# A change to a kernel

A Trainium2 kernel in raw Bass. Each change is traced through the code before it is run; then its result is given, and at the end why.

## The inputs

From the reference program:

~~~python
D_MODEL = 1024
BATCH = 1
SEQ = 512
DEPTH = 1
HEAD_DIM = 64
MIX_WIDTH = D_MODEL
RWKV_WIDTH = MIX_WIDTH // 2
FOX_WIDTH = MIX_WIDTH - RWKV_WIDTH
RWKV_HEADS = RWKV_WIDTH // HEAD_DIM
FOX_HEADS = FOX_WIDTH // HEAD_DIM
DECAY_LORA = 64
AAA_LORA = 64
GATE_LORA = 128
RWKV_IN = 3 * RWKV_WIDTH + DECAY_LORA + AAA_LORA + GATE_LORA
FOX_IN = 3 * FOX_WIDTH + FOX_HEADS
IN_WIDTH = RWKV_IN + FOX_IN
RWKV_SPLITS = [RWKV_WIDTH, 2 * RWKV_WIDTH, 3 * RWKV_WIDTH,
               3 * RWKV_WIDTH + DECAY_LORA, 3 * RWKV_WIDTH + DECAY_LORA + AAA_LORA]
FOX_SPLITS = [FOX_WIDTH, 2 * FOX_WIDTH, 3 * FOX_WIDTH]
Q_BLOCK = 128
N_EXPERTS = 32
TOP_K = 4
D_FF = D_MODEL
MOE_BLOCK = 128
SWIGLU_ALPHA = 1.702
SWIGLU_LIMIT = 7.0
RMS_EPS = 1e-5
RWKV_GN_EPS = 64e-5
kernel_name = "hymba_rwkv7_fox_moe_layer"
_drawn_inputs = setup_inputs
def setup_inputs(seed: int = 0) -> dict:
    key = jax.random.key(seed)
    ks = jax.random.split(key, 25)
    L = DEPTH
    f32 = jnp.float32
    def nrm(k, shape, scale):
        return scale * jax.random.normal(k, shape, f32)
    return {
        "x": jax.random.normal(ks[0], (BATCH, SEQ, D_MODEL), f32),
        "attn_norm_g": 1.0 + nrm(ks[1], (L, D_MODEL), 0.02),
        "w_in": nrm(ks[2], (L, D_MODEL, IN_WIDTH), D_MODEL ** -0.5),
        "rwkv_mu": jax.random.uniform(ks[3], (L, RWKV_IN), f32),
        "rwkv_w0": jax.random.uniform(ks[4], (L, RWKV_WIDTH), f32, -6.0, -0.5),
        "rwkv_w_up": nrm(ks[5], (L, DECAY_LORA, RWKV_WIDTH), 0.5 * DECAY_LORA ** -0.5),
        "rwkv_a0": nrm(ks[6], (L, RWKV_WIDTH), 0.5),
        "rwkv_a_up": nrm(ks[7], (L, AAA_LORA, RWKV_WIDTH), AAA_LORA ** -0.5),
        "rwkv_g_up": nrm(ks[8], (L, GATE_LORA, RWKV_WIDTH), GATE_LORA ** -0.5),
        "rwkv_k_k": 0.85 + nrm(ks[9], (L, RWKV_WIDTH), 0.02),
        "rwkv_k_a": 1.0 + nrm(ks[10], (L, RWKV_WIDTH), 0.02),
        "rwkv_r_k": nrm(ks[11], (L, RWKV_HEADS, HEAD_DIM), 0.1),
        "rwkv_ln_w": 1.0 + nrm(ks[12], (L, RWKV_WIDTH), 0.02),
        "rwkv_ln_b": nrm(ks[13], (L, RWKV_WIDTH), 0.01),
        "fox_f_bias": jax.random.uniform(ks[14], (L, FOX_HEADS), f32, 1.0, 4.0),
        "fox_out_g": 1.0 + nrm(ks[15], (L, FOX_WIDTH), 0.02),
        "w_out": nrm(ks[16], (L, MIX_WIDTH, D_MODEL), MIX_WIDTH ** -0.5),
        "ffn_norm_g": 1.0 + nrm(ks[17], (L, D_MODEL), 0.02),
        "router_w": nrm(ks[18], (L, D_MODEL, N_EXPERTS), D_MODEL ** -0.5),
        "router_b": nrm(ks[19], (L, N_EXPERTS), 0.01),
        "expert_w1": nrm(ks[20], (L, N_EXPERTS, D_MODEL, 2 * D_FF), D_MODEL ** -0.5),
        "expert_b1": nrm(ks[21], (L, N_EXPERTS, 2 * D_FF), 0.01),
        "expert_w2": nrm(ks[22], (L, N_EXPERTS, D_FF, D_MODEL), D_FF ** -0.5),
        "expert_b2": nrm(ks[23], (L, N_EXPERTS, D_MODEL), 0.01),
        "final_norm_g": 1.0 + nrm(ks[24], (D_MODEL,), 0.02),
    }
def setup_inputs(seed=0):
    import zlib
    import numpy as np
    out = dict(_drawn_inputs(seed))
    spreads = {}
    factors = {'rwkv_w_up': 2.772,
     'rwkv_k_k': 3.683,
     'rwkv_ln_w': 3.328,
     'rwkv_ln_b': 6.506,
     'expert_b1': 8.0,
     'expert_b2': 8.0,
     'final_norm_g': 2.852}
    for name, (base, spread) in spreads.items():
        noise = np.random.default_rng([zlib.crc32(name.encode()), seed]).standard_normal(out[name].shape)
        drawn = base * np.exp(spread * noise) if base else spread * noise
        out[name] = __import__('jax').numpy.asarray(drawn.astype(out[name].dtype))
    for name, factor in factors.items():
        out[name] = (out[name] * factor).astype(out[name].dtype)
    return out
~~~

## The kernel

This version passes the check below. Parts that the changes do not touch are left out, as marked.

~~~python
import concourse.bass as bass
from concourse import mybir
from contextlib import ExitStack
# ... lines 4 to 9 stand in the diff
    ALU = mybir.AluOpType
    ACT = mybir.ActivationFunctionType
    AX = mybir.AxisListType.X
    P = 128
    T, D = x.shape[1], x.shape[2]
    TT, KT = T // P, D // P
    H, N = r_k.shape[1], r_k.shape[2]
    HW = H * N
    JT = HW // P
    LORA = w_up.shape[1]
    C = P
    NC = T // C
    MID = C // 2
    FOX0 = 3 * HW + 2 * LORA + g_up.shape[1]
    E, F2 = router_w.shape[2], w1.shape[3]
    FT = F2 // 2 // P
    TOPK = 4
    NS = 96
    EXTRA = -(-T // NS) - 1
    NOVF = 22
    assert NOVF >= T * TOPK // NS and NOVF % 2 == 0
    NB = E + NOVF
# ... lines 32 to 47 stand in the diff
        xs = sb("xs", [P, TT, D])
        hT = sb("hT", [P, KT, T])
        AR = sb("AR", [P, JT, NC, 2 * C])
        BK = sb("BK", [P, JT, NC, 2 * C])
        qk = sb("qk", [P, 2, JT, T])
        shiftbuf = sb("shiftbuf", [P, 2, T + 1])
        def region(t2d, off, size):
            return t2d[:, off:off + size]
        slot_flat = [slots[:, s].rearrange("p k f -> p (k f)") for s in range(CH)]
        S4 = KT * CW
# ... lines 58 to 68 left out
        zrow = aT[:, 2:4, :].rearrange("p j t -> p (j t)")
# ... lines 70 to 105 left out
        ARf = AR[:, :, :, :].rearrange("p j c t -> p (j c t)")
        BKf = BK[:, :, :, :].rearrange("p j c t -> p (j c t)")
        hTf = hT[:, :, :].rearrange("p k t -> p (k t)")
        hrow = region(BKf, 0, 2 * D).rearrange("p (b d) -> p b d", b=2)
# ... lines 110 to 130 stand in the diff
                        ("rk", r_k), ("og", out_g), ("g2", ffn_norm_g)):
            n = 1
            for d in src.shape:
# ... lines 134 to 138 left out
        def vec(nm, j=None):
            a, n = VR[nm]
            return vecT[:, a:a + n] if j is None else vecT[:, a + j:a + j + 1]
        one_minus_ka = vecT[:, vrow:vrow + JT]
        lnw = sb("lnw", [P, HW])
# ... lines 144 to 155 stand in the diff
        stepm = sb("stepm", [P, OFF + T])
# ... lines 157 to 170 left out
        dend = sb("dend", [P, JT, NC])
# ... lines 172 to 178 stand in the diff
        iotaOi = sb("iotaOi", [P, NOVF], i32)
        tokid = sb("tokid", [P, TT], i32)
# ... lines 181 to 195 left out
        slotf = sb("slotf", [P, TT, TOPK])
        sloti = sb("sloti", [P, TT, TOPK], i32)
        ovexp = sb("ovexp", [P, NOVF])
# ... lines 199 to 205 stand in the diff
        bank_free = [sem(f"bank_free{b}") for b in range(8)]
        x_in = [sem(f"x_in{t}") for t in range(TT)]
        vec_in = sem("vec_in")
        bias_in = sem("bias_in")
# ... lines 210 to 250 left out
        slots_ready = sem("slots_ready")
        tables_ready = sem("tables_ready")
        zeros_stored = sem("zeros_stored")
        rows_zeroed = sem("rows_zeroed")
        tokens_stored = sem("tokens_stored")
        idx_in = sem("idx_in")
        h2_stored = [sem(f"h2_stored{t}") for t in range(TT)]
# ... lines 258 to 277 stand in the diff
        gfin_in = sem("gfin_in")
# ... lines 279 to 283 left out
        def put(name, b):
            plan[name] = (b, uses[b])
            uses[b] += 1
        U_ORDER = [12, 13, 14, 15, 0, 1, 2, 3, 4, 5, 6, 7, 8, 9, 10, 11, 16, 17, 18, 19, 20, 21]
        put(("vec",), 0)
# ... lines 289 to 296 stand in the diff
            put(name, nrot % 8)
# ... lines 298 to 310 left out
        for tt in range(TT):
# ... lines 312 to 370 left out
        for tt in range(TT):
            put(("pos", tt), tt % 2)
        def filled(eng, *name):
            b, n = plan[name]
            eng.wait_ge(bank_full[b], n + 1)
        def emptied(eng, *name):
            b, n = plan[name]
# ... lines 378 to 393 stand in the diff
                sp.dma_start(xs[:, tt, :], x[0, tt * P:(tt + 1) * P, :]).then_inc(x_in[tt], 16)
            w_in_v = w_in[0].rearrange("(k p) f -> p k f", p=P)
            for n, ch in enumerate(W_CHUNKS):
                if n >= 2:
                    filled(sp, "u", [m for m in U_ORDER if m // 4 == W_CHUNKS[n - 2]][-1])
                lo = ch * CW
                if ch == 5:
                    sp.dma_start(slots[:, n % 2, :, 0:256], w_in_v[:, :, lo:lo + 256]).then_inc(w_in_loaded[n % 2], 16)
                elif ch == 6:
                    sp.dma_start(slots[:, n % 2], w_in_v[:, :, lo - 256:lo + 256]).then_inc(w_in_loaded[n % 2], 16)
                else:
                    sp.dma_start(slots[:, n % 2], w_in_v[:, :, lo:lo + CW]).then_inc(w_in_loaded[n % 2], 16)
            w_out_v = w_out[0].rearrange("(k p) f -> p k f", p=P)
            for half in range(2):
                if half == 0:
                    filled(sp, "fv", TT - 1)
                else:
                    filled(sp, "XT", TT - 1, LEVELS - 1, 1)
# ... lines 412 to 438 stand in the diff
            for tt in range(TT):
                sp.wait_ge(out_stored[tt], 16)
        @block.gpsimd
        def _(pool):
            steps = [0]
            def step(ins):
                steps[0] += 1
                ins.then_inc(pool_step, 1)
                pool.wait_ge(pool_step, steps[0])
# ... lines 448 to 454 left out
            pool.sem_inc(consts_ready, 1)
# ... lines 456 to 458 left out
            step(nc.gpsimd.memset(blk[N:P, N:P], 1.0))
# ... lines 460 to 466 stand in the diff
            select(identb[:, :], [[-1, P]], ALU.not_equal, 1.0, 0, 1)
# ... lines 468 to 482 left out
            pool.sem_inc(consts_ready, 1)
# ... lines 484 to 486 left out
            step(nc.gpsimd.tensor_copy(iotaE[:, :], iotaEi[:, :]))
# ... lines 488 to 494 stand in the diff
                if kind == "X0" and st[2] == 1 or kind == "P" and st[3] == 1 and st[2] < LEVELS - 1:
# ... lines 496 to 520 left out
            for tt in range(TT):
                pool.wait_ge(slots_ready, tt + 1)
# ... lines 523 to 532 left out
            def gather(b, q, reused=True):
# ... lines 534 to 556 stand in the diff
                    pool.indirect_dma_start(
                        slots[:, tt, 2 * k:2 * k + 2, :].rearrange("p a f -> p (a f)"), None, expert_rows,
                        bass.IndirectOffsetOnAxis(ap=sloti[:, tt, k:k + 1], axis=0)).then_inc(gathered[tt], 16)
        def fox_rms(act, qb):
            act.wait_ge(fox_ms_ready, qb + 1)
            nc.scalar.activation(fst[:, :], fst[:, :], ACT.Sqrt, bias=eps[:, 0:1], scale=1.0 / N).then_inc(fox_rms_ready, 1)
        def fox_out_T(act, qb):
# ... lines 564 to 566 left out
            ins.then_inc(free_of(("foT", qb)), 1)
        @block.scalar
        def _(act):
            at = 0
            for src in (attn_norm_g, mu, w0, a0, k_k, k_a, None, out_g, ffn_norm_g):
                v = r_k[0].rearrange("h n -> (h n)") if src is None else src[0]
                n = v.shape[0] // P
# ... lines 574 to 581 stand in the diff
            act.dma_start(lnw[:, :], ln_w.to_broadcast([P, HW])).then_inc(small_in, 16)
            act.dma_start(lnb[:, :], ln_b.to_broadcast([P, HW])).then_inc(small_in, 16)
            act.dma_start(rw[:, :, :], router_w[0].rearrange("(k p) e -> p k e", p=P)).then_inc(small_in, 16)
            act.dma_start(rb[:, :], router_b.to_broadcast([P, E])).then_inc(small_in, 16)
            act.dma_start(fb[:, :], f_bias.to_broadcast([P, H])).then_inc(small_in, 16)
            steps = [0]
            def step(ins):
                steps[0] += 1
                ins.then_inc(act_step, 1)
                act.wait_ge(act_step, steps[0])
            def root_mean(tt, n, done):
                act.wait_ge(act_sq, n)
                nc.scalar.activation(ss[:, tt:tt + 1], ss[:, tt:tt + 1], ACT.Sqrt, bias=eps[:, 0:1], scale=1.0 / D)\
                    .then_inc(done, 1)
            act.wait_ge(consts_ready, 1)
            for tt in range(TT):
# ... lines 598 to 607 stand in the diff
            for m in U_ORDER:
                filled(act, "u", m)
                src = bank[plan[("u", m)][0]][:, :]
                if m < 14:
                    if nth >= 2:
                        act.wait_ge(mixed, nth - 1)
                    nc.scalar.copy(shiftbuf[:, nth % 2, 1:T + 1], src).then_inc(free_of(("u", m)), 1)
                    nth += 1
                elif m < 18:
                    nc.scalar.mul(qk[:, 0, m - 14, :], src, float(N) ** -0.5).then_inc(free_of(("u", m)), 1)
                else:
                    nc.scalar.copy(qk[:, 1, m - 18, :], src).then_inc(free_of(("u", m)), 1)
                if m == 13:
# ... lines 621 to 623 left out
                    act.sem_inc(lora_ready, 1)
                if m == 3:
                    act.wait_ge(rows_zeroed, 16 * NOVF)
                    for nm, dst, bias in (("z", decay_s, "w0"), ("a", aT, "a0")):
                        for j in range(JT):
                            filled(act, nm, j)
                            nc.scalar.activation(dst[:, j, :], bank[plan[(nm, j)][0]][:, :], ACT.Sigmoid,
                                                 bias=vec(bias, j)).then_inc(free_of((nm, j)), 1)
                if m == 11:
# ... lines 633 to 635 left out
                    for tt in range(TT):
                        filled(act, "g", tt)
                        nc.scalar.copy(G[:, tt, :], bank[plan[("g", tt)][0]][:, :]).then_inc(free_of(("g", tt)), 1)
# ... lines 639 to 673 left out
            for st in rwkv_stages:
# ... lines 675 to 707 left out
                elif kind == "Y":
                    act.wait_ge(gn_var_ready, tt + 1)
                    nc.scalar.activation(gst[:, 1, :], gst[:, 1, :], ACT.Sqrt, bias=eps[:, 1:2], scale=1.0 / N)\
# ... lines 711 to 740 stand in the diff
            npairs = act.value_load(pairs_i[0:1, 0:1], min_val=E // 2, max_val=NB // 2)
            with act.Fori(E // 2, NB // 2) as i:
# ... lines 743 to 748 stand in the diff
                nc.scalar.activation(junk, xs[:, tt, :], ACT.Square, accum_out=ss[:, tt:tt + 1]).then_inc(act_sq, 1)
                root_mean(tt, 2 * TT + tt + 1, normed)
        @block.tensor
        def _(pe):
            def begin(*name):
                b, n = plan[name]
                if n > 0:
                    pe.wait_ge(bank_free[b], n)
                return bank[b]
            def end(ins, *name):
                ins.then_inc(bank_full[plan[name][0]], 1)
# ... lines 760 to 763 left out
            for tt in range(TT):
                pe.wait_ge(hrow_ready, tt + 1)
                for half in range(2):
                    ps = begin("hT", tt, half)
                    for k in range(4):
# ... lines 769 to 786 stand in the diff
            pe.wait_ge(small_in, 16 * 8)
# ... lines 788 to 848 left out
            def scores(i):
                qb, h = units[i]
                j, lo = h // 2, (h % 2) * N
# ... lines 852 to 857 left out
                end(nc.tensor.matmul(ps[:, 0:keys], selh[:, h, :], c3[:, 0:keys], start=False, stop=True), "S", qb, h)
# ... lines 859 to 1061 left out
            def x_transposes(b, q, n):
                pe.wait_ge(xg_loaded[q], n * 16 + 16)
                pe.wait_ge(xt_free, b + 1)
                for k in range(KT):
# ... lines 1066 to 1101 stand in the diff
            with pe.Fori(0, E // 2) as i:
                for q in range(2):
                    block_work(i, q)
            npairs = pe.value_load(pairs_i[0:1, 0:1], min_val=E // 2, max_val=NB // 2)
# ... lines 1106 to 1110 left out
        def _(dve):
            steps = [0]
            def step(ins):
                steps[0] += 1
                ins.then_inc(dve_step, 1)
                dve.wait_ge(dve_step, steps[0])
# ... lines 1117 to 1151 left out
            def mix(nth, m):
# ... lines 1153 to 1155 left out
                if m < 8:
                    dst = (AR if m < 4 else BK)[:, m % 4, :, C:2 * C]
                    cur, prev = (v.rearrange("p (c t) -> p c t", t=C) for v in (cur, prev))
                else:
                    dst = vT[:, m - 8, :] if m < 12 else wa if m == 12 else gl
# ... lines 1161 to 1255 left out
            for st in rwkv_stages:
# ... lines 1257 to 1331 left out
                elif kind == "lg":
                    filled(dve, *st)
                    tensor_tensor(lg[:, tt, :], ps[:, 0:E], rb[:, :], ALU.add).then_inc(free_of(st), 1)
# ... lines 1335 to 1344 left out
            nc.vector.tensor_copy(cnt[:, :], bank[7][:, 0:E]).then_inc(free_of(("cnt",)), 1)
# ... lines 1346 to 1352 left out
            for tt in range(TT):
                filled(dve, "pos", tt)
                nc.vector.tensor_copy(pos[:, :], bank[plan[("pos", tt)][0]][:, 0:E]).then_inc(free_of(("pos", tt)), 1)
# ... lines 1356 to 1359 left out
                first, later, blkid = rt[:, 2, :], rt[:, 3, :], rt[:, 4, :]
                step(tensor_scalar(first, qd[:, :], 0.0, None, ALU.is_equal))
                step(nc.vector.scalar_tensor_tensor(later, qd[:, :], float(E - 1), ovf_base[:, :], ALU.add, ALU.add))
                step(tensor_tensor(blkid, iotaE[:, :], later, ALU.subtract))
                step(tensor_tensor(blkid, blkid, first, ALU.mult))
                step(tensor_tensor(blkid, blkid, later, ALU.add))
                step(tensor_tensor(blkid, blkid, qd[:, :], ALU.subtract))
# ... lines 1367 to 1373 stand in the diff
            step(nc.vector.tensor_copy(pairs_i[:, :], pairs_f[:, 1:2]))
            step(tensor_tensor(ovcmp[:, :, :], ovf_end[:, :].unsqueeze(1).to_broadcast([P, NOVF, E]),
                               iotaO[:, :].unsqueeze(2).to_broadcast([P, NOVF, E]), ALU.is_le))
# ... lines 1377 to 1379 left out
            dve.sem_inc(tables_ready, 1)
            for tt in range(TT):
# ... lines 1382 to 1423 stand in the diff
            npairs = dve.value_load(pairs_i[0:1, 0:1], min_val=E // 2, max_val=NB // 2)
            with dve.Fori(E // 2, NB // 2) as i:
                with dve.If(i < npairs):
# ... lines 1427 to 1430 left out
            for tt in range(TT):
# ... lines 1432 to 1436 left out
                dve.sem_inc(summed, 1)
# ... lines 1438 to 1447 left out
def kernel(**inputs):
# ... lines 1449 to 1454 left out
    for name in _INS:
        a = _np.ascontiguousarray(inputs[name])
        arrays[f"in_{name}_dram"] = a
        args.append(nc.dram_tensor(f"in_{name}_dram", a.shape, _mybir.dt.from_np(a.dtype), kind="ExternalInput").ap())
    for i, (shape, dtype) in enumerate(_OUTS):
        dt = _mybir.dt.from_np(_np.dtype(dtype))
        args.append(nc.dram_tensor(f"out_{i}_dram", shape, dt, kind="ExternalOutput").ap())
# ... lines 1462 to 1465 left out
~~~

## The check

Each version is built for the chip and then run in the instruction-level simulator with its race detector on. The run must end, and the outputs must be finite and agree with the reference within bounds. A version can fail by a data race, a semaphore race, a deadlock, NaN or inf, wrong values, a read of memory that it has not written, or a refusal by the build. The simulator fills memory that was never written with NaN and refuses most reads of bytes that still belong to an earlier tile.

## Change 1, to the kernel above

~~~diff
--- before.py
+++ after.py
@@ -4,6 +4,7 @@
 def hymba_layer(nc, x, attn_norm_g, w_in, mu, w0, w_up, a0, a_up, g_up, k_k, k_a, r_k, ln_w, ln_b,
                 f_bias, out_g, w_out, ffn_norm_g, router_w, router_b, w1, b1, w2, b2, final_norm_g, out):
     f32 = mybir.dt.float32
+    f32r = mybir.dt.float32r
     bf16 = mybir.dt.bfloat16
     i32 = mybir.dt.int32
     u32 = mybir.dt.uint32
@@ -32,16 +33,27 @@
     CH = 6
     CW = 512
     W1C = F2 // CW
+    UNITS = 2 * CH
+    RAW, HI, LO = 6, 4, 3
+    assert 2 * UNITS % RAW == 0 and 2 * UNITS % HI == 0 and 2 * UNITS % LO == 0
+    UNIT_OF = [(c, kh) for c in range(W1C) for kh in range(2)] + [(c, kh) for kh in range(2) for c in range(W1C, CH)]
+    ROWB = NB + 6
+    assert ROWB * NS % P == 0
     KAPPA = 0.6065306597126334
     LEVELS = 7
     RMS_EPS, GN_EPS = 1e-5, 64e-5
-    slot_tokens = nc.dram_tensor("slot_tokens", [(NB + 2) * NS, 1], i32).ap()
+    slot_tokens = nc.dram_tensor("slot_tokens", [ROWB * NS, 1], i32).ap()
     h2_rows = nc.dram_tensor("h2_rows", [T, D], f32).ap()
-    expert_rows = nc.dram_tensor("expert_rows", [NB * NS, D], f32).ap()
+    expert_rows = nc.dram_tensor("expert_rows", [(NB + 1) * NS, D], f32).ap()
     ctx = ExitStack()
     with ctx:
+        end_of = {}
         def sb(name, shape, dt=f32):
-            return ctx.enter_context(nc.sbuf_tensor(name, shape, dt))
+            tensor = ctx.enter_context(nc.sbuf_tensor(name, shape, dt))
+            end_of[name] = nc.sbuf_base
+            return tensor
+        def rounded(name, owner, owner_words, first_word, shape):
+            return nc.alloc_sbuf_tensor_at(name, shape, f32r, offset=end_of[owner] - 4 * (owner_words - first_word))
         def sem(name):
             return ctx.enter_context(nc.semaphore(name))
         slots = sb("slots", [P, CH, KT, CW])
@@ -110,21 +122,27 @@
         junk = region(ARf, 0, D)
         squares = region(BKf, 2 * D, D)
         xg = region(ARf, 0, 2 * D).rearrange("p (b d) -> p b d", b=2)
-        xT = region(ARf, 2048, 2 * KT * NS).rearrange("p (b k s) -> p b k s", b=2, k=KT)
-        hg = region(BKf, 0, 4 * NS).rearrange("p (b i s) -> p b i s", b=2, i=2)
-        hl = region(BKf, 384, 4 * NS).rearrange("p (b i s) -> p b i s", b=2, i=2)
-        hs = region(BKf, 768, 4 * NS).rearrange("p (b i s) -> p b i s", b=2, i=2)
-        hm = region(BKf, 1152, 4 * NS).rearrange("p (b i s) -> p b i s", b=2, i=2)
-        actT = region(BKf, 1536, 2 * FT * NS).rearrange("p (b f s) -> p b f s", b=2, f=FT)
-        oTs = region(BKf, 3072, 8 * NS).rearrange("p (b i s) -> p b i s", b=2, i=4)
+        xTf = region(ARf, 2 * D, KT * NS)
+        act = region(ARf, 2 * D + KT * NS, FT * P)
+        hg, hs, hl = (region(BKf, n * CW, CW).rearrange("p (b s) -> p b s", b=2) for n in range(3))
         ovcmp = region(BKf, 3072, NOVF * E).rearrange("p (o e) -> p o e", e=E)
         rt = region(BKf, 3072 + NOVF * E, 6 * E).rearrange("p (n e) -> p n e", e=E)
+        BW = JT * NC * 2 * C
+        x_hi, x_lo = (rounded(f"x_{nm}", "BK", BW, o, [P, KT, NS]) for nm, o in (("hi", 3 * CW), ("lo", 3 * CW + KT * NS)))
+        a_hi = rounded("a_hi", "BK", BW, 3072, [P, FT, NS])
+        sel = rounded("sel", "BK", BW, 3072 + FT * NS, [2 * E, 2, NS])
+        a_lo = rounded("a_lo", "hT", BW, 3 * D, [P, FT, NS])
+        b2r = rounded("b2r", "hT", BW, 2 * D, [2 * E, D])
+        b1r = rounded("b1r", "qk", BW, 2 * D, [2 * E, F2])
+        raw = [slots[:, 2 + r // 2, r % 2 * 4:r % 2 * 4 + 4, :] for r in range(RAW)]
+        w_hi = [rounded(f"hi{r}", "slots", CH * S4, r * S4 // 2, [P, KT // 2, CW]) for r in range(HI)]
+        w_lo = [rounded(f"lo{r}", "slots", CH * S4, (10 + r) * S4 // 2, [P, KT // 2, CW]) for r in range(2)]
+        w_lo.append(rounded("lo2", "qk", BW, 0, [P, KT // 2, CW]))
         onehot = region(qkf, 0, TT * TOPK * E).rearrange("p (t k e) -> p t k e", t=TT, e=E)
         ob = region(hTf, 0, 2 * D).rearrange("p (b d) -> p b d", b=2)
         gfin = region(hTf, 2048, D)
         outb = [region(hTf, 3072, D), region(hTf, 0, D)]
-        b1rows = region(slot_flat[5], 0, F2)
-        b2rows = region(slot_flat[5], F2, D)
+        biasrows = region(slot_flat[0], 0, F2 + D)
         VR = {}
         vrow = 0
         for nm, src in (("g1", attn_norm_g), ("mu", mu), ("w0", w0), ("a0", a0), ("kk", k_k), ("ka", k_a),
@@ -144,12 +162,9 @@
         lnb = sb("lnb", [P, HW])
         rw = sb("rw", [P, KT, E])
         rb = sb("rb", [P, E])
+        expert_row = sb("expert_row", [2 * E, E])
         fb = sb("fb", [P, H])
         wff = sb("wff", [P, KT, H])
-        b1T = sb("b1T", [P, 2 * FT, E])
-        b2T = sb("b2T", [P, KT, E])
-        b1c = sb("b1c", [P, 2, 2 * FT])
-        b2c = sb("b2c", [P, 2, KT])
         ident = sb("ident", [P, P])
         blk = sb("blk", [P, P])
         OFF = (TT - 1) * P
@@ -172,7 +187,7 @@
         mid = sb("mid", [P, JT, NC])
         bonus = sb("bonus", [P, TT, H])
         gst = sb("gst", [P, 3, H])
-        zero_i = sb("zero_i", [P, (NB + 2) * NS // P + 1], i32)
+        zero_i = sb("zero_i", [P, ROWB * NS // P], i32)
         iotaE = sb("iotaE", [P, E])
         iotaO = sb("iotaO", [P, NOVF])
         iotaEi = sb("iotaEi", [P, E], i32)
@@ -199,7 +214,7 @@
         blkexp = sb("blkexp", [P, NOVF], i32)
         pairs_f = sb("pairs_f", [P, 2])
         pairs_i = sb("pairs_i", [P, 1], i32)
-        idx_all = sb("idx_all", [NS, NB + 2], i32)
+        idx_all = sb("idx_all", [NS, ROWB], i32)
         idx = sb("idx", [NS, 2], i32)
         bank = [ctx.enter_context(nc.psum_tensor(f"bank{b}", [P, 512], f32)) for b in range(8)]
         bank_full = [sem(f"bank_full{b}") for b in range(8)]
@@ -258,20 +273,24 @@
         idx_copied = sem("idx_copied")
         waited = sem("waited")
         xg_loaded = [sem(f"xg_loaded{q}") for q in range(2)]
-        w_loaded = [sem(f"w_loaded{c}") for c in range(CH)]
+        raw_loaded = [sem(f"raw_loaded{r}") for r in range(RAW)]
+        hi_ready = sem("hi_ready")
+        lo_ready = [sem(f"lo_ready{n}") for n in range(2)]
+        unit_used = sem("unit_used")
+        bias_split = sem("bias_split")
         xt_full = sem("xt_full")
         xt_free = sem("xt_free")
-        hid_full = [sem(f"hid_full{p}") for p in range(2)]
+        x_hi_ready = sem("x_hi_ready")
+        x_lo_ready = sem("x_lo_ready")
+        sel_set = sem("sel_set")
         hid_free = [sem(f"hid_free{p}") for p in range(2)]
-        bias_ready = sem("bias_ready")
         glu_ready = sem("glu_ready")
         sig_ready = sem("sig_ready")
         lin_ready = sem("lin_ready")
-        swi_ready = sem("swi_ready")
         act_ready = sem("act_ready")
-        ot_full = [sem(f"ot_full{p}") for p in range(2)]
-        ot_free = [sem(f"ot_free{p}") for p in range(2)]
-        y_full = [sem(f"y_full{p}") for p in range(2)]
+        at_full = sem("at_full")
+        a_hi_ready = sem("a_hi_ready")
+        a_lo_ready = sem("a_lo_ready")
         y_free = [sem(f"y_free{p}") for p in range(2)]
         store_done = [sem(f"store_done{q}") for q in range(2)]
         gathered = [sem(f"gathered{t}") for t in range(TT)]
@@ -289,8 +308,6 @@
         for tt in range(TT):
             for half in range(2):
                 put(("hT", tt, half), (1 + 2 * tt + half) % 4)
-        put(("b1",), 4)
-        put(("b2",), 5)
         nrot = 0
         def rot(name):
             nonlocal nrot
@@ -378,16 +395,25 @@
             eng.wait_ge(bank_free[b], n + 1)
         def free_of(name):
             return bank_free[plan[name][0]]
-        def every_other(ap, s):
-            return ap.rearrange("p (f s) -> p f s", s=2)[:, :, s]
+        def by_gpsimd(n):
+            return n % 3 == 1
+        def low_part(i, n):
+            m = 2 * UNITS // 3 * i
+            if by_gpsimd(n):
+                return lo_ready[1], m + (n // 3 + 1 + RAW // 3)
+            return lo_ready[0], m * 2 + (n // 3 * 2 + 1 + (n % 3 == 2) + RAW // 3 * 2)
+        def wait_used(eng, i, n):
+            eng.wait_ge(unit_used, i * (2 * UNITS) + (n + 1 + HI))
         block = ctx.enter_context(nc.Block())
         W_CHUNKS = [3, 0, 1, 2, 4, 5, 6]
         W1_T = w1[0].rearrange("e (k p) f -> p e k f", p=P)
         W2_T = w2[0].rearrange("e (k p) f -> p e k f", p=P)
-        def load_expert_chunk(eng, e, c):
+        def load_unit(eng, e, n):
+            c, kh = UNIT_OF[n % UNITS]
             src, off = (W1_T, c * CW) if c < W1C else (W2_T, (c - W1C) * CW)
-            eng.dma_start(slots[:, c], src[:, bass.ds(e, 1), :, off:off + CW].rearrange("p a k f -> p (a k) f"))\
-               .then_inc(w_loaded[c], 16)
+            k = slice(kh * KT // 2, (kh + 1) * KT // 2)
+            eng.dma_start(raw[n % RAW], src[:, bass.ds(e, 1), k, off:off + CW].rearrange("p a k f -> p (a k) f"))\
+               .then_inc(raw_loaded[n % RAW], 16)
         @block.sync
         def _(sp):
             for tt in range(TT):
@@ -412,27 +438,29 @@
                 sp.dma_start(slots[:, half], w_out_v[:, :, half * CW:(half + 1) * CW]).then_inc(w_out_loaded[half], 16)
             filled(sp, "yT", TT - 1)
             emptied(sp, "Y", TT - 1)
-            for c in range(2, CH):
-                load_expert_chunk(sp, 0, c)
-            for c in range(2):
-                filled(sp, "o", TT - 1, c)
-                load_expert_chunk(sp, 0, c)
-            def next_expert(b, e):
-                for c in range(CH):
-                    if c < W1C:
-                        sp.wait_ge(hid_full[c % 2], b * 2 + (c // 2 - 1))
-                    else:
-                        sp.wait_ge(ot_full[c - W1C], b)
-                    load_expert_chunk(sp, e, c)
-            with sp.Fori(1, E) as b:
-                next_expert(b, b)
+            for n in range(RAW):
+                load_unit(sp, 0, n)
+            filled(sp, "o", TT - 1, 0)
+            for g in range(2):
+                sp.dma_start(biasrows[g * E:(g + 1) * E, 0:F2], b1[0]).then_inc(bias_in, 16)
+                sp.dma_start(biasrows[g * E:(g + 1) * E, F2:F2 + D], b2[0]).then_inc(bias_in, 16)
+            def next_units(i, q, e, first=0):
+                for u in range(first, UNITS):
+                    n = q * UNITS + u
+                    sp.wait_ge(*low_part(i, n - RAW))
+                    load_unit(sp, e, n)
+            next_units(0, 0, 0, RAW)
+            next_units(0, 1, 1)
+            with sp.Fori(1, E // 2) as i:
+                for q in range(2):
+                    next_units(i, q, i * 2 + q)
             sp.wait_ge(tables_ready, 1)
             npairs = sp.value_load(pairs_i[0:1, 0:1], min_val=E // 2, max_val=NB // 2)
             with sp.Fori(E // 2, NB // 2) as i:
                 with sp.If(i < npairs):
                     for q in range(2):
                         e = sp.value_load(blkexp[0:1, bass.ds(i * 2 + (q - E), 1)], min_val=0, max_val=E - 1)
-                        next_expert(i * 2 + q, e)
+                        next_units(i, q, e)
             for tt in range(TT):
                 sp.wait_ge(out_ready, tt + 1)
                 sp.dma_start(out[0, tt * P:(tt + 1) * P, :], outb[tt % 2]).then_inc(out_stored[tt], 16)
@@ -460,7 +488,7 @@
             pool.sem_inc(consts_ready, 1)
             step(nc.gpsimd.memset(zrow, 0.0))
             for o in range(NOVF):
-                pool.dma_start(expert_rows[(E + o) * NS:(E + o + 1) * NS, :], zrow[0:NS, :]).then_inc(rows_zeroed, 16)
+                pool.dma_start(expert_rows[(E + o + 1) * NS:(E + o + 2) * NS, :], zrow[0:NS, :]).then_inc(rows_zeroed, 16)
             step(nc.gpsimd.memset(stepm[:, :], 1.0))
             select(stepm[:, :], [[1, OFF + T]], ALU.is_ge, 0.0, -OFF, -1)
             step(nc.gpsimd.memset(identb[:, :], 0.0))
@@ -488,7 +516,7 @@
             step(nc.gpsimd.tensor_copy(iotaO[:, :], iotaOi[:, :]))
             step(nc.gpsimd.memset(zero_i[:, :], 0))
             pool.sem_inc(consts_ready, 1)
-            nrow = (NB + 2) * NS // P
+            nrow = ROWB * NS // P
             pool.dma_start(slot_tokens.rearrange("(p n) a -> p (n a)", p=P), zero_i[:, 0:nrow]).then_inc(zeros_stored, 16)
             for st in rwkv_stages:
                 kind, tt = st[0], st[1]
@@ -534,23 +562,37 @@
                 if reused:
                     pool.wait_ge(xt_full, b)
                     pool.sem_inc(waited, 1)
-                nc.gpsimd.tensor_copy(idx[:, q:q + 1], idx_all[:, bass.ds(b, 1)]).then_inc(idx_copied, 1)
+                nc.gpsimd.tensor_copy(idx[:, q:q + 1], idx_all[:, bass.ds(b + 1, 1)]).then_inc(idx_copied, 1)
                 pool.wait_ge(idx_copied, b + 1)
                 pool.sem_inc(waited, 1)
                 pool.indirect_dma_start(xg[0:NS, q, :], None, h2_rows,
                                         bass.IndirectOffsetOnAxis(ap=idx[:, q:q + 1], axis=0))\
                     .then_inc(xg_loaded[q], 16)
+            def low_parts(i, n):
+                wait_used(pool, i, n - LO)
+                pool.wait_ge(hi_ready, i * (2 * UNITS) + (n + 1))
+                nc.gpsimd.tensor_tensor(w_lo[n % LO][:, :, :], raw[n % RAW], w_hi[n % HI][:, :, :], ALU.subtract)\
+                    .then_inc(lo_ready[1], 1)
+            def block_work(i, q):
+                for u in range(UNITS):
+                    n = q * UNITS + u
+                    if by_gpsimd(n):
+                        low_parts(i, n)
+                    if u == 1:
+                        gather(i * 2 + (q + 1), 1 - q)
             gather(0, 0, False)
+            pool.sem_inc(lo_ready[1], RAW // 3)
+            pool.wait_ge(bias_split, 1)
             with pool.Fori(0, E // 2) as i:
-                gather(i * 2 + 1, 1)
-                gather(i * 2 + 2, 0)
+                for q in range(2):
+                    block_work(i, q)
             npairs = pool.value_load(pairs_i[0:1, 0:1], min_val=E // 2, max_val=NB // 2)
             with pool.Fori(E // 2, NB // 2) as i:
                 with pool.If(i < npairs):
-                    gather(i * 2 + 1, 1)
-                    gather(i * 2 + 2, 0)
+                    for q in range(2):
+                        block_work(i, q)
             for q in range(2):
-                pool.wait_ge(store_done[q], npairs * 16 + 16)
+                pool.wait_ge(store_done[q], npairs * 16 + (16 + 16 * q))
             pool.sem_inc(waited, 1)
             for tt in range(TT):
                 for k in range(TOPK):
@@ -574,8 +616,6 @@
                 act.dma_start(vec_rows[at:at + n, :], v.rearrange("(j p) -> j p", p=P)).then_inc(vec_in, 16)
                 at += n
             act.dma_start(wff[:, :, :], w_in[0, :, w_in.shape[2] - H:].rearrange("(k p) f -> p k f", p=P)).then_inc(ff_in, 16)
-            act.dma_start(b1rows[0:E, :], b1[0]).then_inc(bias_in, 16)
-            act.dma_start(b2rows[0:E, :], b2[0]).then_inc(bias_in, 16)
             act.dma_start(lora_up[0:LORA, :], w_up[0]).then_inc(small_in, 16)
             act.dma_start(lora_up[LORA:P, :], a_up[0]).then_inc(small_in, 16)
             act.dma_start(gup, g_up[0]).then_inc(small_in, 16)
@@ -598,10 +638,6 @@
                 act.wait_ge(x_in[tt], 16)
                 nc.scalar.activation(junk, xs[:, tt, :], ACT.Square, accum_out=ss[:, tt:tt + 1]).then_inc(act_sq, 1)
                 root_mean(tt, tt + 1, sumsq_ready)
-            filled(act, "b1")
-            nc.scalar.copy(b1T[:, :, :], bank[4][:, 0:2 * FT * E].rearrange("p (j e) -> p j e", e=E)).then_inc(free_of(("b1",)), 1)
-            filled(act, "b2")
-            nc.scalar.copy(b2T[:, :, :], bank[5][:, 0:KT * E].rearrange("p (j e) -> p j e", e=E)).then_inc(free_of(("b2",)), 1)
             act.wait_ge(vec_ready, 1)
             act.wait_ge(consts_ready, 3)
             nth = 0
@@ -711,30 +747,50 @@
                         .then_inc(gn_std_ready, 1)
                 elif kind == "yT":
                     move(st, hT[:, 0:JT, tt * P:(tt + 1) * P], ps.rearrange("p (j t) -> p j t", j=JT))
+            act.wait_ge(bias_in, 64)
+            act.wait_ge(tables_ready, 1)
+            nc.scalar.copy(b1r[:, :], biasrows[0:2 * E, 0:F2])
+            nc.scalar.copy(b2r[:, :], biasrows[0:2 * E, F2:F2 + D]).then_inc(bias_split, 1)
+            def high_part(i, n):
+                r = n % RAW
+                act.wait_ge(raw_loaded[r], i * (2 * UNITS // RAW * 16) + (n // RAW + 1) * 16)
+                wait_used(act, i, n - HI)
+                nc.scalar.copy(w_hi[n % HI][:, :, :], raw[r]).then_inc(hi_ready, 1)
+            def x_high(b):
+                act.wait_ge(xt_free, b + 2)
+                nc.scalar.copy(x_hi[:, :, :], xTf.rearrange("p (k s) -> p k s", k=KT)).then_inc(x_hi_ready, 1)
+            def act_high(b, c):
+                act.wait_ge(at_full, b * W1C + (c + 1))
+                o = c % 2 * 2 * NS
+                nc.scalar.copy(a_hi[:, 2 * c:2 * c + 2, :], bank[4 + c // 2][:, o:o + 2 * NS].rearrange("p (f s) -> p f s", f=2))\
+                    .then_inc(a_hi_ready, 1)
+            def store_previous(i, q):
+                b = i * 2 + q
+                act.wait_ge(store_done[1 - q], i * 16 + 16)
+                wait_used(act, i, q * UNITS - 1)
+                for h in range(2):
+                    nc.scalar.copy(ob[0:NS, 1 - q, h * CW:(h + 1) * CW], bank[6 + h][0:NS, :]).then_inc(y_free[h], 1)
+                for h in range(2):
+                    act.wait_ge(y_free[h], b + 1)
+                act.dma_start(expert_rows[bass.ds(b * NS, NS), :], ob[0:NS, 1 - q, :]).then_inc(store_done[1 - q], 16)
             def block_work(i, q):
                 b = i * 2 + q
-                for c in range(W1C):
-                    act.wait_ge(glu_ready, b * W1C + (c + 1))
-                    nc.scalar.activation(hs[:, c % 2], hg[:, c % 2], ACT.Sigmoid, scale=1.702).then_inc(sig_ready, 1)
-                act.wait_ge(bias_ready, b + 1)
-                for h in range(2):
-                    act.wait_ge(ot_full[h], b + 1)
-                    for t in range(4):
-                        ins = nc.scalar.activation(oTs[:, h, t], bank[4 + h][:, t * NS:(t + 1) * NS], ACT.Identity,
-                                                   bias=b2c[:, q, 4 * h + t:4 * h + t + 1])
-                    ins.then_inc(ot_free[h], 1)
-                act.wait_ge(store_done[q], i * 16 + 16)
-                for h in range(2):
-                    act.wait_ge(y_full[h], b + 1)
-                    nc.scalar.copy(ob[0:NS, q, h * CW:(h + 1) * CW], bank[6 + h][0:NS, :]).then_inc(y_free[h], 1)
-                for h in range(2):
-                    act.wait_ge(y_free[h], b + 2)
-                act.dma_start(expert_rows[bass.ds(b * NS, NS), :], ob[0:NS, q, :]).then_inc(store_done[q], 16)
-            act.wait_ge(tables_ready, 1)
+                for u in range(UNITS):
+                    high_part(i, q * UNITS + u)
+                    if u == 3:
+                        store_previous(i, q)
+                    if u in (5, 7, 9, 11):
+                        c = (u - 5) // 2
+                        act.wait_ge(glu_ready, b * W1C + (c + 1))
+                        nc.scalar.activation(hs[0:NS, c % 2], hg[0:NS, c % 2], ACT.Sigmoid, scale=1.702).then_inc(sig_ready, 1)
+                    if u in (8, 10, 11):
+                        act_high(b, {8: 0, 10: 1, 11: 2}[u])
+                x_high(b + 1)
+                act_high(b, 3)
+            act.wait_ge(bias_split, 2)
             for q in range(2):
-                act.sem_inc(ot_free[q], 1)
-                act.sem_inc(y_free[q], 1)
                 act.sem_inc(store_done[q], 16)
+            x_high(0)
             with act.Fori(0, E // 2) as i:
                 for q in range(2):
                     block_work(i, q)
@@ -743,6 +799,7 @@
                 with act.If(i < npairs):
                     for q in range(2):
                         block_work(i, q)
+            store_previous(npairs, 0)
             act.dma_start(gfin, final_norm_g.rearrange("(a d) -> a d", a=1).to_broadcast([P, D])).then_inc(gfin_in, 16)
             for tt in range(TT):
                 act.wait_ge(summed, tt + 1)
@@ -769,18 +826,6 @@
                         o = (half * 4 + k) * P
                         ins = nc.tensor.transpose(ps[:, k * P:(k + 1) * P], hrow[:, tt % 2, o:o + P], ident[:, :])
                     end(ins, "hT", tt, half)
-            pe.wait_ge(bias_in, 32)
-            ps = begin("b1")
-            for j in range(FT):
-                for s in range(2):
-                    n = 2 * j + s
-                    ins = nc.tensor.transpose(ps[:, n * E:(n + 1) * E], every_other(b1rows[0:E, 2 * j * P:2 * (j + 1) * P], s),
-                                              ident[0:E, 0:E])
-            end(ins, "b1")
-            ps = begin("b2")
-            for j in range(KT):
-                ins = nc.tensor.transpose(ps[:, j * E:(j + 1) * E], b2rows[0:E, j * P:(j + 1) * P], ident[0:E, 0:E])
-            end(ins, "b2")
             for tt in range(TT):
                 emptied(pe, "hT", tt, 0)
                 emptied(pe, "hT", tt, 1)
@@ -1066,36 +1111,50 @@
                     ins = nc.tensor.transpose(bank[k // 4][:, (k % 4) * NS:(k % 4 + 1) * NS],
                                               xg[0:NS, q, k * P:(k + 1) * P], ident[0:NS, 0:NS])
                 ins.then_inc(xt_full, 1)
+            def unit(i, q, u, bank_, x_of, midway=None):
+                n = q * UNITS + u
+                c, kh = UNIT_OF[u]
+                pe.wait_ge(*low_part(i, n))
+                if kh == 0:
+                    bias = b1r[:, c * CW:(c + 1) * CW] if c < W1C else b2r[:, (c - W1C) * CW:(c - W1C + 1) * CW]
+                    nc.tensor.matmul(bank_[0:NS, :], sel[:, q, :], bias, start=True, stop=False)
+                for k in range(KT // 2):
+                    x_h, x_l = (x[:, kh * KT // 2 + k, :] for x in x_of)
+                    w_h, w_l = w_hi[n % HI][:, k, :], w_lo[n % LO][:, k, :]
+                    last = kh == 1 and k == KT // 2 - 1
+                    nc.tensor.matmul(bank_[0:NS, :], x_h, w_l, start=False, stop=False)
+                    nc.tensor.matmul(bank_[0:NS, :], x_h, w_h, start=False, stop=False)
+                    ins = nc.tensor.matmul(bank_[0:NS, :], x_l, w_h, start=False, stop=last)
+                    if k == 1 and midway:
+                        midway()
+                ins.then_inc(unit_used, 1)
+            def act_transposes(b, c):
+                pe.wait_ge(act_ready, b * W1C + (c + 1))
+                for f in range(2):
+                    o = (c % 2 * 2 + f) * NS
+                    ins = nc.tensor.transpose(bank[4 + c // 2][:, o:o + NS], act[0:NS, (2 * c + f) * P:(2 * c + f + 1) * P],
+                                              ident[0:NS, 0:NS])
+                ins.then_inc(at_full, 1)
             def block_work(i, q):
                 b = i * 2 + q
-                pe.wait_ge(xt_free, b + 2)
+                pe.wait_ge(x_lo_ready, b + 1)
+                pe.wait_ge(sel_set, b + 1)
                 for c in range(W1C):
-                    pe.wait_ge(w_loaded[c], b * 16 + 16)
                     pe.wait_ge(hid_free[c % 2], b * 2 + (c // 2 + 1))
-                    for t in range(2):
-                        for s in range(2):
-                            o = (2 * t + s) * NS
-                            for k in range(KT):
-                                ins = nc.tensor.matmul(bank[2 + c % 2][:, o:o + NS], every_other(slots[:, c, k, 2 * t * P:2 * (t + 1) * P], s),
-                                                       xT[:, q, k, :], start=(k == 0), stop=(k == KT - 1))
-                    ins.then_inc(hid_full[c % 2], 1)
+                    for kh in range(2):
+                        unit(i, q, 2 * c + kh, bank[2 + c % 2], (x_hi, x_lo))
+                    if c > 0:
+                        act_transposes(b, c - 1)
+                for h in range(2):
+                    pe.wait_ge(y_free[h], b + 1)
+                pe.wait_ge(a_lo_ready, b * W1C + 2)
+                unit(i, q, 8, bank[6], (a_hi, a_lo))
                 x_transposes(b + 1, 1 - q, i + q)
-                pe.wait_ge(act_ready, b * W1C + W1C)
-                for h in range(2):
-                    pe.wait_ge(w_loaded[W1C + h], b * 16 + 16)
-                    pe.wait_ge(ot_free[h], b + 1)
-                    for t in range(4):
-                        for f in range(FT):
-                            ins = nc.tensor.matmul(bank[4 + h][:, t * NS:(t + 1) * NS],
-                                                   slots[:, W1C + h, f, t * P:(t + 1) * P], actT[:, q, f, :],
-                                                   start=(f == 0), stop=(f == FT - 1))
-                    ins.then_inc(ot_full[h], 1)
-                for h in range(2):
-                    pe.wait_ge(ot_free[h], b + 2)
-                    pe.wait_ge(y_free[h], b + 1)
-                    for t in range(4):
-                        ins = nc.tensor.transpose(bank[6 + h][0:NS, t * P:(t + 1) * P], oTs[:, h, t, :], ident[:, :])
-                    ins.then_inc(y_full[h], 1)
+                unit(i, q, 9, bank[7], (a_hi, a_lo), midway=lambda: act_transposes(b, 3))
+                pe.wait_ge(a_lo_ready, b * W1C + 4)
+                unit(i, q, 10, bank[6], (a_hi, a_lo))
+                unit(i, q, 11, bank[7], (a_hi, a_lo))
+            pe.sem_inc(unit_used, HI)
             pe.sem_inc(xt_full, 1)
             x_transposes(0, 0, 0)
             pe.wait_ge(tables_ready, 1)
@@ -1367,7 +1426,7 @@
                 step(nc.vector.scalar_tensor_tensor(slotm[:, :], blkid, float(NS), pos[:, :], ALU.mult, ALU.add))
                 step(tensor_tensor(slotk[:, :, :], onehot[:, tt], slotm[:, :].unsqueeze(1).to_broadcast([P, TOPK, E]), ALU.mult))
                 step(nc.vector.tensor_reduce(slotf[:, tt, :], slotk[:, :, :], AX, ALU.add))
-                nc.vector.tensor_copy(sloti[:, tt, :], slotf[:, tt, :]).then_inc(slots_ready, 1)
+                tensor_scalar(sloti[:, tt, :], slotf[:, tt, :], float(NS), None, ALU.add).then_inc(slots_ready, 1)
             step(tensor_scalar(rt[:, 1, 0:NOVF // 2], iotaO[:, 0:NOVF // 2], 2.0, ovf_end[:, E - 1:E], ALU.mult, ALU.is_lt))
             step(nc.vector.tensor_reduce(pairs_f[:, 0:1], rt[:, 1, 0:NOVF // 2], AX, ALU.add))
             step(tensor_scalar(pairs_f[:, 1:2], pairs_f[:, 0:1], float(E // 2), None, ALU.add))
@@ -1382,42 +1441,65 @@
                 dve.wait_ge(gates_ready, tt + 1)
                 step(nc.vector.reciprocal(gsum[:, tt:tt + 1], gsum[:, tt:tt + 1]))
                 step(tensor_scalar(gate[:, tt, :], gate[:, tt, :], gsum[:, tt:tt + 1], None, ALU.mult))
+            dve.wait_ge(bias_split, 1)
+            for dst, o, w in ((b1r, 0, F2), (b2r, F2, D)):
+                ins = tensor_tensor(dst[E:2 * E, :], biasrows[E:2 * E, o:o + w], dst[E:2 * E, :], ALU.subtract)
+            ins.then_inc(bias_split, 1)
+            step(tensor_tensor(expert_row[:, :], ident[0:2 * E, 0:E], ident[0:2 * E, E:2 * E], ALU.add))
             for tt in range(TT):
                 dve.wait_ge(h2_stored[tt], 16)
-            def take_x(b, q):
+            def take_x(b):
                 dve.wait_ge(xt_full, b + 2)
                 for half in range(2):
-                    ins = tensor_tensor(xT[:, q, half * 4:half * 4 + 4, :],
+                    ins = tensor_tensor(xTf.rearrange("p (k s) -> p k s", k=KT)[:, half * 4:half * 4 + 4, :],
                                         bank[half][:, 0:4 * NS].rearrange("p (k s) -> p k s", k=4),
                                         vec("g2")[:, half * 4:half * 4 + 4].unsqueeze(2).to_broadcast([P, 4, NS]), ALU.mult)
                 ins.then_inc(xt_free, 1)
+                dve.wait_ge(xt_free, b + 2)
+                dve.wait_ge(x_hi_ready, b + 1)
+                tensor_tensor(x_lo[:, :, :], xTf.rearrange("p (k s) -> p k s", k=KT), x_hi[:, :, :], ALU.subtract)\
+                    .then_inc(x_lo_ready, 1)
+            def act_low(b, c):
+                dve.wait_ge(a_hi_ready, b * W1C + (c + 1))
+                o = c % 2 * 2 * NS
+                tensor_tensor(a_lo[:, 2 * c:2 * c + 2, :], bank[4 + c // 2][:, o:o + 2 * NS].rearrange("p (f s) -> p f s", f=2),
+                              a_hi[:, 2 * c:2 * c + 2, :], ALU.subtract).then_inc(a_lo_ready, 1)
+            def swiglu(i, q, c):
+                b, p = i * 2 + q, c % 2
+                wait_used(dve, i, q * UNITS + 2 * c + 1)
+                pairs = bank[2 + p][0:NS, :].rearrange("p (f s) -> p f s", s=2)
+                tensor_scalar(hg[0:NS, p], pairs[:, :, 0], 7.0, None, ALU.min).then_inc(glu_ready, 1)
+                tensor_scalar(hl[0:NS, p], pairs[:, :, 1], 7.0, -7.0, ALU.min, ALU.max).then_inc(hid_free[p], 1)
+                dve.wait_ge(glu_ready, b * W1C + (c + 1))
+                dve.wait_ge(hid_free[p], b * 2 + (c // 2 + 2))
+                step_(nc.vector.scalar_tensor_tensor(hl[0:NS, p], hl[0:NS, p], 1.0, hg[0:NS, p], ALU.add, ALU.mult), b, c)
+                dve.wait_ge(sig_ready, b * W1C + (c + 1))
+                tensor_tensor(act[0:NS, c * CW // 2:(c + 1) * CW // 2], hl[0:NS, p], hs[0:NS, p], ALU.mult).then_inc(act_ready, 1)
+            def step_(ins, b, c):
+                ins.then_inc(lin_ready, 1)
+                dve.wait_ge(lin_ready, b * W1C + (c + 1))
             def block_work(i, q, e):
                 b = i * 2 + q
-                nc.vector.tensor_copy(b1c[:, q, :].unsqueeze(2), b1T[:, :, bass.ds(e, 1)])
-                nc.vector.tensor_copy(b2c[:, q, :].unsqueeze(2), b2T[:, :, bass.ds(e, 1)]).then_inc(bias_ready, 1)
-                dve.wait_ge(bias_ready, b + 1)
-                for c in range(W1C):
-                    p, n = c % 2, b * 2 + c // 2
-                    dve.wait_ge(hid_full[p], n + 1)
-                    for s, dst, done in ((0, hg, glu_ready), (1, hl, hid_free[p])):
-                        for t in range(2):
-                            o = (2 * t + s) * NS
-                            v = 2 * (2 * c + t) + s
-                            ins = tensor_scalar(dst[:, p, t], bank[2 + p][:, o:o + NS], b1c[:, q, v:v + 1], 7.0,
-                                                ALU.add, ALU.min)
-                        ins.then_inc(done, 1)
-                    dve.wait_ge(hid_free[p], n + 2)
-                    tensor_scalar(hm[:, p], hl[:, p], -7.0, 1.0, ALU.max, ALU.add).then_inc(lin_ready, 1)
-                    dve.wait_ge(sig_ready, b * W1C + (c + 1))
-                    tensor_tensor(hg[:, p], hg[:, p], hs[:, p], ALU.mult).then_inc(swi_ready, 1)
-                    dve.wait_ge(lin_ready, b * W1C + (c + 1))
-                    dve.wait_ge(swi_ready, b * W1C + (c + 1))
-                    tensor_tensor(actT[:, q, 2 * c:2 * c + 2, :], hg[:, p], hm[:, p], ALU.mult).then_inc(act_ready, 1)
-                take_x(b + 1, 1 - q)
+                nc.vector.tensor_copy(sel[:, q, :].unsqueeze(2), expert_row[:, bass.ds(e, 1)].unsqueeze(1).to_broadcast([2 * E, NS, 1]))\
+                    .then_inc(sel_set, 1)
+                for u in range(UNITS):
+                    n = q * UNITS + u
+                    if not by_gpsimd(n):
+                        wait_used(dve, i, n - LO)
+                        dve.wait_ge(hi_ready, i * (2 * UNITS) + (n + 1))
+                        tensor_tensor(w_lo[n % LO][:, :, :], raw[n % RAW], w_hi[n % HI][:, :, :], ALU.subtract)\
+                            .then_inc(lo_ready[0], 1)
+                    if u in (4, 6, 8, 10):
+                        swiglu(i, q, (u - 4) // 2)
+                    if u in (7, 9, 11):
+                        act_low(b, (u - 7) // 2)
+                take_x(b + 1)
+                act_low(b, 3)
             dve.sem_inc(xt_free, 1)
             for p in range(2):
                 dve.sem_inc(hid_free[p], 1)
-            take_x(0, 0)
+            dve.sem_inc(lo_ready[0], RAW // 3 * 2)
+            take_x(0)
             with dve.Fori(0, E // 2) as i:
                 for q in range(2):
                     block_work(i, q, i * 2 + q)
~~~

### Trace

1. Hunks in order.
- `f32r` and constants: `UNITS`=12, `RAW`=6, `HI`=4, `LO`=3, `ROWB`=60; `expert_rows` grows by one block; `rounded` places f32r tensors over owners.
- Views: `xTf`, `act` in AR; `hg/hs/hl`, `x_hi/x_lo`, `a_hi`, `sel` in BK; `a_lo`, `b2r` in hT; `b1r`, `lo2` in qk; `raw`, `w_hi`, `w_lo`, `biasrows` in slots.
- `expert_row` added, bias tables removed; `zero_i`, `idx_all` resized; new semaphores; `put` of b1 and b2 removed.
- Helpers `low_part`, `wait_used`, `load_unit`.
- Sync: unit loads, bias DMAs. Pool: shifted zero rows, `gather` column `b + 1`, `low_parts`, final `store_done` wait.
- Scalar: bias split, `high_part`, `x_high`, `act_high`, `store_previous`.
- Tensor: `unit`, `act_transposes`, banks 0 to 7. Vector: `sloti` plus NS, `take_x`, `act_low`, `swiglu`.

2. Layout, in words per partition. S4=4096, BW=4096, NB=54, and 60·96/128=45 satisfies the assert. Slots: `w_hi` 0..8192, `raw` 8192..20480, two `w_lo` 20480..24576. BK: `hg/hs/hl` 0..1536, x 1536..3072, `a_hi` 3072..3840, `sel` 3840..4032. hT: `ob` 0..2048, `b2r` 2048..3072, `a_lo` 3072..3840. qk: `lo2` 0..2048, `b1r` 2048..4096. AR: `xTf` 2048..2816, `act` 2816..3840. The new views are mutually disjoint. `biasrows` (0..3072) lies under `w_hi[0]` and `w_hi[1]`; `act.wait_ge(bias_split, 2)` precedes the first `high_part`, and the value 2 needs both the scalar and the vector readers finished.

3. A shadowed name? `act = region(ARf, ...)` collides with the engine parameter `act`. Inside the scalar block the parameter wins and no tensor use occurs there; `act_transposes` and `swiglu` sit in the pe and dve functions and see the tensor.

4. Low-part counts. Per i there are 24 units: 8 on pool, 16 on vector, pre-increments 2 and 4. n=0 gives `lo_ready[0]` ≥ 5, n=1 `lo_ready[1]` ≥ 3, n=2 `lo_ready[0]` ≥ 6. Sync at n−6=0 waits for 5 before reloading `raw[0]`. At i=1, n−6=−6: 16−4+1+4=17, and unit 18 of i=0 is the 13th vector unit, 4+13=17. At n−6=−5: 8−2+1+2=9, unit 19 is the 7th pool unit, 2+7=9. The low part itself waited on `hi_ready`, so the scalar read of `raw` is covered too. `raw_loaded`: four loads per slot per i, 64·i, matching `2 * UNITS // RAW * 16`.

5. `unit_used` starts at 4. `wait_used(act, 0, -4)` needs 1; `wait_used(dve, 0, -3)` needs 2; unit n done gives n+5, as the formula asks. The pool wait for n=1 needs 3. The rings are safe: `w_hi` waits for unit n−4, `w_lo` for n−3.

6. A wait cycle in a block? `high_part(5)` needs unit 1, then the Sigmoid needs `glu_ready` from `swiglu` at u=4, which needs unit 1 and `hi_ready` 5. Tensor runs units 2, 3, then `act_transposes(b, 0)`; unit 4 needs `hid_free[0]` from that swiglu. Scalar `act_high(0)` at u=8 follows `high_part(8)` (unit 4); vector `act_low(0)` at u=7 follows low parts 5, 6. Vector low part 8 needs unit 5. `act_high(1)` follows `high_part(10)` (unit 6); units 6, 7 need `hid_free[1]` from swiglu 1 at u=6 and low parts 6, 7. Vector u=9 needs hi 9 and unit 6, then `act_low(1)`; hi 9 and Sigmoid c=2 at u=9 need swiglu 2 at u=8 (unit 5). Unit 8 waits `a_lo_ready` 2 and proceeds. Sigmoid c=3 comes from swiglu 3 at u=10 (unit 7); vector low 11 needs unit 8. `x_high(b+1)` needs the first half of `take_x`, after `x_transposes`; `act_high(3)` needs the midway transposes, which need `act_ready` from swiglu 3. Each wait resolves.

7. PSUM bank 4. `act_transposes(b, 1)` writes columns 192..384 after unit 5, waiting only on `act_ready` 2. The readers of columns 0..192: `act_high(0)` after unit 4, and `act_low(0)` at vector u=7. Swiglu 1 at u=6 releases `act_ready` 2 before vector reaches `act_low(0)`. So the tensor write to bank 4 has no wait on either read: scalar issues Sigmoid c=1 at u=7, then `high_part(8)`, then `act_high(0)`, while the `act_ready` increment follows that same Sigmoid on the vector side. The Trainium skill, "PSUM — Partial Sum Buffer", states that two engines on one bank and quadrant collide even at disjoint columns. All 128 partitions are touched by both. This is an unordered pair on every block, starting at b=0.

8. Bank 5 likewise: `act_transposes(b, 3)` runs midway through unit 9 after `act_ready` 4; `act_high(2)` at u=11 comes after Sigmoid c=3, and `act_low(2)` at vector u=11 after swiglu 3. Nothing orders them before the transposes. The old code kept banks 4 and 5 apart with `ot_full`/`ot_free`, both removed.

9. Other buffers. `x_lo` is rewritten in `take_x(b+1)` after `xt_full`, which follows unit 8, so units 0 to 7 are done. `xTf` is rewritten after `x_hi_ready` of the previous round. `sel[:, q]` first written at b=0 overlaps `rt` (3776..3968) and `ovcmp`, both vector-engine buffers; the last use of `ovcmp` is in left-out lines. `hs` reuse: Sigmoid c=2 waits `glu_ready` 3, issued after the c=0 multiply on vector, in queue order only.

10. First store. `store_previous(0, 0)` copies banks 6 and 7, rows 0..96, into dummy block 0 with `wait_used(act, 0, -1)` = 4, met by the pre-increment. Some of the earlier users of those banks are left out. Row shift: block b−1 lands at b·NS, `sloti` gains NS, `gather` reads column b+1; `store_done[1]` ends at npairs·16+32, matching the pool wait. The last `gather` column, 55, is under 60.

11. Operands. Every f32r tensor is written by an engine copy or subtract before the matmuls read it; the bias residual uses two SBUF inputs both starting at partition 32. Whether the builder accepts `alloc_sbuf_tensor_at` aliases, the Trainium skill does not say. The bias DMA into `slots[:, 0]` waits `filled(sp, "o", TT - 1, 0)`, as the old chunk-0 load did.

12. Weighing. Counts and indices hold, and no deadlock appears. The unordered accesses to banks 4 and 5 touch different columns, so a detector that works by address would let them through, while one that works by bank stops at block 0. The author removed per-bank guards here, yet the old code also separated banks strictly, which suggests the check honours banks. The bank 4 pair of step 7 should be met first; a pass remains the next most likely result, with a build refusal over f32r behind it.

Verdict before the run: it fails with a data race (chance of passing: 40 in 100).

### Result

The version failed with a data race.

~~~text
PsumBankConflict: PSUM bank conflict (core 0): PE WRITE(bank4) and the earlier Activation READ(bank4) both use PSUM bank 4, partitions 0-31, and nothing orders them: the earlier instruction is Activation instruction #264 and engine PE is only synchronized with Activation instructions through #262.
Prior Instruction I-1798 : ACT TensorCopy wait:S[at_full]>=R[Activation_tmp_1772] out=[dt.float32r@a_hi_51_set:[[768, 128], [1, 192]]] in=[dt.float32@bank4_set:[[512, 128], [1, 192]]]  update:S[a_hi_ready]++1
Current Instruction I-4893 :  PE Matmult wait:S[act_ready]>=R[PE_tmp_4890] out=[dt.float32@bank4_set+192:[[512, 128], [1, 96]]] in=[dt.float32@ident_set:[[128, 96], [1, 96]], dt.float32@AR_set+3072:[[4096, 96], [1, 128]]] start_tensor_calc=True stop_tensor_calc=True is_transpose=True tile_size=(128, 128) tile_position=(0, 0) 
~~~

## Trying a fix

Step 7 found this: the Activation read I-1798 is `act_high(b, 0)` on bank 4, columns 0 to 191, and PE's I-4893 is `act_transposes(b, 1)` at column 192. Step 8 names the bank 5 twin. The second transposes of each bank must await the first's `a_lo_ready`.

~~~diff
--- before.py
+++ after.py
@@ -1131,4 +1131,6 @@
             def act_transposes(b, c):
                 pe.wait_ge(act_ready, b * W1C + (c + 1))
+                if c % 2 == 1:
+                    pe.wait_ge(a_lo_ready, b * W1C + c)
                 for f in range(2):
                     o = (c % 2 * 2 + f) * NS
~~~

`act_low(b, c - 1)` follows `act_high(b, c - 1)` through `a_hi_ready`, so one wait closes both reads of banks 4 and 5. The first needs units up to 4 and comes after unit 5; the second needs units up to 8 and sits inside unit 9, so no cycle arises. Later even transposes already follow the waits for 2 and 4. A hidden fault in left-out handovers or in the f32r arithmetic remains the main risk. Chance of passing: 77 in 100.

The patched version passed the check.

The run confirms that the added wait closes the fault and builds no deadlock; the patched version was not run on a chip. It cures the fault at both odd chunks, though no run tested bank 5 alone. It gives up an overlap: the transposes of c=1 and c=3, and the tensor work queued behind them, now wait for `act_low` of the chunk before. The packing of two chunks in a bank stays.

## Why change 1 failed

The deciding rule is in the message and in the Trainium skill, "PSUM — Partial Sum Buffer": accesses by two engines to one bank and quadrant need an order, even at disjoint columns. On a chip, an overlap raises `PSUM_COLLISION` and the reader mostly gets wrong data. Before the change, `pe.wait_ge(ot_free[h], b + 1)` held the tensor writes to bank 4 + h until the scalar engine's four reads of the block before were done.

The trace in hindsight. The verdict was right, and step 7 decided it. These details of the trace are false, and none bears on the fault. In step 6, `swiglu` at u=4 does not need `hi_ready` 5, because unit 4 belongs to GpSimd (`by_gpsimd(4)`) and the last value that the vector engine has waited for is 4; likewise `high_part(9)` needs unit 5 and not swiglu 2. In step 9, `sel` (3840..4032) overlaps `rt` but not `ovcmp`, which ends at word 3776; it is `a_hi` that overlaps `ovcmp`. Also in step 9, the `hs` reuse is not held by queue order only: swiglu 2 waits for unit 5, which TensorE issues after `act_transposes(b, 0)`, and those transposes waited for the `act_ready` of the c=0 multiply. The result settles step 12's doubt about the detector, which for two engines in PSUM works by bank and quadrant, and the build accepts the f32r aliases of step 11. Step 8's fault, bank 5 with c=2 and c=3, was not reported; in the patched version c=3 waits for the `a_lo_ready` of c=2. Steps 9 and 10 rested in part on left-out lines, and the patch leaves the places they discuss as they were.

To carry over. When a change packs several pipelined results into one PSUM bank, check that any two accesses by different engines to one bank and quadrant, reads and writes alike, are ordered by a wait or a chain of waits, even where their columns differ.
